# A change to a kernel

A Trainium2 kernel in Tile. Each change is traced through the code before it is run; then its result is given, and at the end why.

## The inputs

From the reference program:

~~~python
D_MODEL = 1024
BATCH = 1
SEQ = 512
DEPTH = 2
DEC_BATCH = 8
DEC_SEQ = 8
PAST_LEN = 256
PAGE_SIZE = 128
BRANCH_WIDTH = D_MODEL // 2
N_BRANCH = 3
S5_WIDTH = BRANCH_WIDTH
S5_GROUP = 16
S5_GROUPS = S5_WIDTH // S5_GROUP
S5_STATE = 64
FOX_HEAD_DIM = 64
FOX_HEADS = BRANCH_WIDTH // FOX_HEAD_DIM
FOX_WIDTH = FOX_HEADS * FOX_HEAD_DIM
Q_BLOCK = 128
SSD_WIDTH = BRANCH_WIDTH
SSD_HEAD_DIM = 64
SSD_HEADS = SSD_WIDTH // SSD_HEAD_DIM
SSD_GROUPS = 2
SSD_STATE = 128
SSD_CONV = 4
SSD_CHUNK = 128
SSD_CONV_DIM = SSD_WIDTH + 2 * SSD_GROUPS * SSD_STATE
D_IN = N_BRANCH * D_MODEL + S5_WIDTH + 3 * FOX_WIDTH + FOX_HEADS + SSD_WIDTH + SSD_CONV_DIM + SSD_HEADS
D_FF = ((8 * D_MODEL // 3 + 127) // 128) * 128
N_EXPERTS = 8
TOP_K = 2
D_FF_EXPERT = D_MODEL
N_DENSE = (DEPTH + 1) // 2
N_MOE = DEPTH // 2
ALPHA = (2 * DEPTH) ** 0.25
BETA = (8 * DEPTH) ** -0.25
LN_EPS = 1e-5
RMS_EPS = 1e-5
kernel_name = 'hybrid_s5_fox_ssd_decoder_step'
~~~

The reference program's inputs, by name, type and shape:

~~~text
x_prompt: float32 [1, 512, 1024]
x_sample: float32 [8, 8, 1024]
cache_k: float32 [2, 20, 128, 8, 64]
cache_v: float32 [2, 20, 128, 8, 64]
cache_logf: float32 [2, 20, 128, 8]
page_table: int32 [8, 2]
state_s5_re: float32 [2, 8, 32, 64]
state_s5_im: float32 [2, 8, 32, 64]
state_conv: float32 [2, 8, 3, 1024]
state_ssd: float32 [2, 8, 8, 64, 128]
w_in: float32 [2, 1024, 6672]
b_gate: float32 [2, 3, 1024]
b_fgate: float32 [2, 8]
s5_lam_re: float32 [2, 32, 64]
s5_lam_im: float32 [2, 32, 64]
s5_log_dt: float32 [2, 32]
s5_b_re: float32 [2, 32, 64, 16]
s5_b_im: float32 [2, 32, 64, 16]
s5_c_re: float32 [2, 32, 16, 64]
s5_c_im: float32 [2, 32, 16, 64]
s5_d: float32 [2, 512]
s5_w_glu: float32 [2, 512, 512]
s5_b_glu: float32 [2, 512]
ssd_conv_w: float32 [2, 4, 1024]
ssd_conv_b: float32 [2, 1024]
ssd_dt_bias: float32 [2, 8]
ssd_a_log: float32 [2, 8]
ssd_d: float32 [2, 8]
ssd_norm_w: float32 [2, 512]
w_branch_s5: float32 [2, 512, 1024]
w_branch_fox: float32 [2, 512, 1024]
w_branch_ssd: float32 [2, 512, 1024]
w_o: float32 [2, 1024, 1024]
ln1_g: float32 [2, 1024]
ln1_b: float32 [2, 1024]
ln2_g: float32 [2, 1024]
ln2_b: float32 [2, 1024]
ffn_w_gate: float32 [1, 1024, 2816]
ffn_w_up: float32 [1, 1024, 2816]
ffn_w_down: float32 [1, 2816, 1024]
moe_w_router: float32 [1, 1024, 8]
moe_b_router: float32 [1, 8]
moe_w_gate: float32 [1, 8, 1024, 1024]
moe_w_up: float32 [1, 8, 1024, 1024]
moe_w_down: float32 [1, 8, 1024, 1024]
~~~

## The kernel

This version passes the check below. Parts that the changes do not touch are left out, as marked.

~~~python
import math
from contextlib import ExitStack, nullcontext
import concourse.bass as bass
import concourse.tile as tile
from concourse import mybir
from concourse._compat import with_exitstack
F32 = mybir.dt.float32
F32R = mybir.dt.float32r
I32 = mybir.dt.int32
U32 = mybir.dt.uint32
AF = mybir.ActivationFunctionType
OP = mybir.AluOpType
AX = mybir.AxisListType
ET = mybir.EngineType
PSUM = bass.MemoryType.PSUM
DRAM = bass.MemoryType.DRAM
P = 128
D = 1024
NP_ = 512
NB, NS = 8, 8
T = NP_ + NB * NS
HF = T // 2
KT = D // P
# ... lines 24 to 26 left out
C_GATE, C_U, C_Q, C_K, C_V, C_FG, C_Z, C_XBC, C_DT = 0, 3072, 3584, 4096, 4608, 5120, 5128, 5640, 6664
DFF = 2816
NE, FE = 8, 1024
CAP = 176
# ... lines 31 to 43 stand in the diff
    act, dve, pool, pe, sp = nc.scalar, nc.vector, nc.gpsimd, nc.tensor, nc.sync
    consts = ctx.enter_context(tc.tile_pool(name="consts", bufs=1))
    wk = ctx.enter_context(tc.tile_pool(name="wk", bufs=2))
    ps = ctx.enter_context(tc.tile_pool(name="ps", bufs=1, space=PSUM))
    dr = ctx.enter_context(tc.tile_pool(name="dr", bufs=1, space=DRAM))
    xx = ctx.enter_context(ExitStack())
# ... lines 50 to 56 stand in the diff
        return U("A", shape, dt, name)
    def SW(name="s"):
        return U("S", [P, 512], F32, name)
    def phase(name, **bufs):
        st_ = ExitStack()
        cur["pool"] = st_.enter_context(tc.tile_pool(name=name, bufs=1, reuse_waits="tile"))
        cur["bufs"] = bufs
        return st_
    def W5(name="w"):
        return U("W", [P, 512], F32, name)
    def V5(name="v"):
        return wk.tile([P, 512], F32, name=name, tag="v5", bufs=4)
    def MM(n=HF, name="mm"):
        return ps.tile([P, 512], F32, name=name, tag="mm", bufs=2)
    def PX(name="px"):
        return ps.tile([P, 512], F32, name=name, tag="px", bufs=2)
    def PA(name="pa"):
        return ps.tile([P, 512], F32, name=name, tag="pa", bufs=1)
    def PF(name="pf"):
        return ps.tile([P, 512], F32, name=name, tag="pf", bufs=2)
    def P5(name="p5"):
        return ps.tile([P, 512], F32, name=name, tag="p5", bufs=1)
    def cp(out, in_):
        return act.activation(out, in_, AF.Copy)
    def mul(e, out, a, b):
        return e.tensor_tensor(out, a, b, op=OP.mult)
# ... lines 83 to 86 left out
    def stt(out, a, s, b, op0, op1):
        dve.scalar_tensor_tensor(out, a, s, b, op0=op0, op1=op1)
# ... lines 89 to 96 left out
    def bc(ap, axis, n):
        u = ap.unsqueeze(axis)
        shp = list(u.shape)
        shp[axis] = n
        return u.to_broadcast(shp)
    def dexp(out, x, n):
        ki_ = wk.tile([P, 80], I32, name="eki", bufs=1)
        f = wk.tile([P, 3, 80], F32, name="ef", bufs=1)
# ... lines 105 to 133 left out
    pidx = consts.tile([P, 1], I32, name="pidx")
    pool.iota(pidx, pattern=[[0, 1]], base=0, channel_multiplier=1)
    pb_i = consts.tile([P, 1], I32, name="pb_i")
    dve.tensor_scalar(pb_i, pidx, 3, None, op0=OP.arith_shift_right)
# ... lines 138 to 182 left out
    dve.tensor_scalar(me_i, pidx, 4, 1, op0=OP.arith_shift_right, op1=OP.bitwise_and)
# ... lines 184 to 193 left out
    sp.dma_start(out=pgt, in_=pt_flat.unsqueeze(0).to_broadcast([P, 16]))
    pgi = []
# ... lines 196 to 198 left out
        dve.tensor_tensor(t, t, pidx.to_broadcast([P, 16]), op=OP.add)
# ... lines 200 to 209 left out
        sp.dma_start(out=xt[:n], in_=src)
    def x_tr(i):
        n = P if i < 4 else 64
        xt = xts[i]
        for k0 in (0, 4):
            pt = (PX, PF)[k0 // 4]("xp")
            pv = pt.rearrange("p (k t) -> p k t", k=4)
            for k in range(4):
                tr(pv[:, k, :n], xt[:n, (k0 + k) * P:(k0 + k + 1) * P], n)
            s = slice(i * P, i * P + n)
            split(xh[:, k0:k0 + 4, s], xl[:, k0:k0 + 4, s], pv[:, :, :n])
# ... lines 221 to 223 left out
    def wload(src, c0, ncol, kt, after=None):
# ... lines 225 to 231 left out
        if after is not None:
            tc.add_manual_dep(i_.ins, after.ins.name, mybir.DependencyInfo(
                mybir.DependencyClass.Sync, mybir.DependencyReason.DATA), reason="gather first")
        return raw
    def wsplit(raw, ncol, kt, e=None):
        w = []
        for a in range(0, kt, 4):
            n = min(4, kt - a)
# ... lines 240 to 245 left out
            if e is None:
# ... lines 247 to 250 left out
            w.append((hi, lo))
        return w
    def mm3(outs, w, kt, x, sls, st=True, sp_=True, m=P):
        for o, s in zip(outs, sls):
            for k in range(kt):
                wh_, wl_ = w[k // 4]
# ... lines 257 to 263 stand in the diff
        for hs in (((0,), (1,)) if by_half else ((0, 1),)):
            for j in range(ncol // P):
                w = wsplit(first.pop(0) if first else wload(src, c0 + j * P, P, kt), P, kt)
                o = [MM()[:, :HF] for h in hs]
                mm3(o, w, kt, x, [HS[h] for h in hs])
# ... lines 269 to 271 left out
    KZ = [dr.tile([4, P, 256], F32, name=f"KZ{l}") for l in range(2)]
    KD = [dr.tile([4, P, 2, 512], F32, name=f"KD{l}") for l in range(2)]
    QD = [dr.tile([4, P, 2, 512], F32, name=f"QD{l}") for l in range(2)]
    VD = [dr.tile([4, P, 512], F32, name=f"VD{l}") for l in range(2)]
    XD = [dr.tile([8, P, T], F32, name=f"XD{l}") for l in range(2)]
    FD = [dr.tile([4, P, T], F32, name=f"FD{l}") for l in range(2)]
    YS = [dr.tile([4, P, T], F32, name=f"YS{l}") for l in range(2)]
    MD = [dr.tile([8, P, T], F32, name=f"MD{l}") for l in range(2)]
    GD = [dr.tile([24, P, T], F32, name=f"GD{l}") for l in range(2)]
    ZD = [dr.tile([4, P, T], F32, name=f"ZD{l}") for l in range(2)]
    CD = [dr.tile([P, 2, 16, 144], F32, name=f"CD{l}") for l in range(2)]
    BD = [dr.tile([P, 16, 2, P], F32, name=f"BD{l}") for l in range(2)]
    UD = [dr.tile([512, 576], F32, name=f"UD{l}") for l in range(2)]
    YD = [dr.tile([512, 576], F32, name=f"YD{l}") for l in range(2)]
    CTD = [dr.tile([8, 512], F32, name=f"CTD{l}") for l in range(2)]
    a8 = [consts.tile([P, 2, 8, 16], F32, name=f"a8{l}") for l in range(2)]
    def cmul(e, orr, oi, ar, ai, br_, bi, t):
        mul(e, orr, ar, br_)
        mul(e, t, ai, bi)
        sub(e, orr, orr, t)
# ... lines 292 to 298 stand in the diff
        for i, nm in enumerate(("s5_lam_re", "s5_lam_im")):
            sp.dma_start(out=lam[:, i, :].rearrange("p (a n) -> p a n", a=2),
                         in_=A[nm][l].rearrange("(a g) n -> g a n", a=2))
        ldt = wk.tile([P, 16], F32, name="ldt", bufs=1)
        for a in range(2):
            sp.dma_start(out=ldt[a * 64:(a + 1) * 64],
                         in_=A["s5_log_dt"][l, a * 16:(a + 1) * 16].unsqueeze(0).to_broadcast([64, 16]))
        dq = wk.tile([P, 4], F32, name="dq", bufs=1)
        dl = lamt[:4, 256:384]
# ... lines 308 to 320 stand in the diff
        bb = s5b[:, 0:512].rearrange("p (i g c) -> p i g c", i=2, g=16)
        cc = s5b[:, 512:1024].rearrange("p (i g c) -> p i g c", i=2, g=16)
        lr, li, dt, th, mag, kf, r, rc, wv, sn, cs, ar, ai, nr, den, qr, qi, t1 = [sm[:, i] for i in range(18)]
# ... lines 324 to 330 left out
        ki = wk.tile([P, 16], I32, name="ki", bufs=1)
# ... lines 332 to 337 left out
        stt(r, kf, -c1, th, OP.mult, OP.add)
        stt(r, kf, -c2, r, OP.mult, OP.add)
        stt(r, kf, -c3, r, OP.mult, OP.add)
        lim = 3.1415925
        for src, off, dst in ((r, 0.0, sn), (r, math.pi / 2, cs)):
# ... lines 343 to 367 left out
        def powers(t, i1):
            tmp = wk.tile([P, 4, 16], F32, name="ptmp", bufs=1)
            for s, n in ((1, 1), (2, 2), (4, 4)):
                o = i1 + s
                m = lambda q: bc(t[:, q, i1 + s - 1, :], 1, n)
                v = lambda q: t[:, q, i1:i1 + n, :]
                cmul(e, t[:, 0, o:o + n, :], t[:, 1, o:o + n, :], m(0), m(1), v(0), v(1), tmp[:, :n])
# ... lines 375 to 390 stand in the diff
        cp(s5b[:, 512:1024], pt)
        bbd = []
        for i in range(2):
            t_ = V5("bbd").rearrange("p (g a c) -> p g a c", g=16, a=2)
            pool.memset(t_, 0.0)
# ... lines 396 to 408 stand in the diff
            mul(en, o0, cr, pr_)
            mul(en, t_, ci, pi_)
            sub(en, o0, o0, t_)
            mul(en, o1, cr, pi_)
            mul(en, t_, ci, pr_)
            stt(o1, o1, -1.0, t_, OP.mult, OP.subtract)
# ... lines 415 to 427 stand in the diff
                    pe.matmul(pt[g * 32:(g + 1) * 32, 0:P], lhsT=bbd[i][:, q * 4 + g].rearrange("p a c -> p (a c)"),
                              rhs=ca[:, i, g, 0:8].rearrange("p t c -> p (t c)"), start=(i == 0), stop=(i == 1))
            kz = wk.tile([P, HF], F32, name="kz", tag="v288", bufs=4)
            pool.memset(kz[:, 0:P], 0.0)
# ... lines 432 to 437 stand in the diff
            for s in range(8):
                act.dma_start(out=uc[a][s * 16:(s + 1) * 16],
                              in_=UD[l].rearrange("(g c) (s k) -> s c g k", c=16, s=8)[7 - s, :, a * 16:(a + 1) * 16])
        V = [UA([P, 16, 73], name=f"V{i}") for i in range(2)]
        s5s = V5("s5s")
        s5f = V5("s5f")
        vs = [s5s[:, i * P:(i + 1) * P].rearrange("p (g b) -> p g b", g=16) for i in range(2)]
        h0 = [s5s[:, (2 + i) * P:(3 + i) * P] for i in range(2)]
        for i, nm in enumerate(("state_s5_re", "state_s5_im")):
            sh = wk.tile([P, HF], F32, name="sh", tag="v288", bufs=4)[:, 0:P]
            for a in range(2):
                act.dma_start(out=sh[:, a * 64:(a + 1) * 64],
                              in_=A[nm][l].rearrange("b (a g) n -> a b g n", a=2)[a])
# ... lines 451 to 455 left out
        for q in range(4):
            bm = UA([P, 4, 2, P], name="bmu")
            act.dma_start(out=bm, in_=BD[l][:, q * 4:q * 4 + 4])
            for i in range(2):
                pt = P5()
                pv = pt[:, :288].rearrange("p (g k) -> p g k", g=4)
# ... lines 462 to 495 left out
        for b in range(1, 8):
            C = [bc(V[i][:, :, 8 + b * 8], 2, 7) for i in range(2)]
# ... lines 498 to 531 left out
        for q in range(4):
# ... lines 533 to 540 left out
            for a in range(2):
                tu = tus[:, a:8:2]
                pt = P5()
                pv = pt[:, :288].rearrange("p (g k) -> p g k", g=4)
# ... lines 545 to 548 left out
                yv = yg[a][:, q * 4:q * 4 + 4, :]
# ... lines 550 to 598 left out
    def load_params(l):
        params_dma(l)
        params_tr(l)
    def params_dma(l):
        prow[l] = rows = V5("prow")[:104, 0:P]
        for nm, r0, n in (("b_gate", R_BG, 24), ("ln1_g", R_L1G, 8), ("ln1_b", R_L1B, 8), ("ln2_g", R_L2G, 8),
                          ("ln2_b", R_L2B, 8), ("ssd_conv_w", R_CW, 32), ("ssd_conv_b", R_CB, 8),
                          ("s5_b_glu", R_GLU, 4), ("ssd_norm_w", R_NW, 4)):
            s = A[nm][l]
            if len(s.shape) == 2:
                s = s.rearrange("a b -> (a b)")
            sp.dma_start(out=rows[r0:r0 + n], in_=s.rearrange("(r c) -> r c", c=P))
        for i, nm in enumerate(("b_fgate", "ssd_dt_bias", "ssd_a_log", "ssd_d")):
            sp.dma_start(out=tokp[l][:, i * 8:(i + 1) * 8], in_=A[nm][l].unsqueeze(0).to_broadcast([P, 8]))
    def params_tr(l):
        rows = prow[l]
        pt = PX()
        tr(pt[:, :104], rows, 104)
        cp(prm[l], pt[:, :104])
        dve.tensor_scalar(prm[l][:, R_BG:R_BG + 24], prm[l][:, R_BG:R_BG + 24], 0.5, None, op0=OP.mult)
        dve.tensor_scalar(prm[l][:, R_CW:R_CB + 8], prm[l][:, R_CW:R_CB + 8], 0.5, None, op0=OP.mult)
        dve.tensor_scalar(prm[l][:, R_NW:R_NW + 4], prm[l][:, R_NW:R_NW + 4], 0.5, None, op0=OP.mult)
# ... lines 621 to 627 stand in the diff
            if h == 0:
                us[j] = wk.tile([P, 8, 72], F32, name="us", tag="xp", bufs=4)
            ov = o.rearrange("p (k s) -> p s k", s=8)
            for a, b, k0 in (((0, 36, 8),), ((0, 28, 44), (28, 36, 0)))[h]:
                cp(us[j][:, :, k0:k0 + b - a], ov[:, :, a:b])
            if h == 1:
                i_ = pool.dma_start(out=UD[l][j * P:(j + 1) * P].rearrange("p (s k) -> p s k", s=8), in_=us[j])
                if j == 0:
                    S["late"] = i_
            for at, f in hooks:
                if (j, h) == at:
                    f()
        colblocks(A["w_in"][l], C_U, 512, 8, X, ev_u, by_half=True, first=first)
    def mixer(l):
        w_in = A["w_in"][l]
        raw = wload_fd(w_in)
        w = wsplit(raw, 16, 8)
        fd = wk.tile([16, T], F32, name="fd", tag="xp", bufs=4)
        o = [MM()[:16, :HF] for h in range(2)]
        mm3(o, w, 8, X, HS, m=16)
        for h in range(2):
            cp(fd[:, HS[h]], o[h])
        pt = PX()
        pv = pt[:, :80].rearrange("p (i c) -> p i c", c=16)
# ... lines 652 to 675 left out
        stt(ss[:, 2], ss[:, 2], 2.0, ss[:, 0], OP.mult, OP.mult)
        lf1 = lf.rearrange("p i a h -> p (i a h)")
        stt(lf1, lf1, 0.0, ss[:, 2], OP.max, OP.add)
# ... lines 679 to 681 left out
        S["lf"] = lf
        cs8 = wk.tile([P, 8, 24], F32, name="cs8", bufs=1)
        pt = PX()
        for j0 in (0, 4):
            cst = W5("cst")
            act.dma_start(out=cst[:24], in_=A["state_conv"][l].rearrange("b j c -> (b j) c")[:, j0 * P:j0 * P + 512])
            for j in range(4):
                tr(pt[:, (j0 + j) * 24:(j0 + j + 1) * 24], cst[:24, j * P:(j + 1) * P], 24)
        cp(cs8.rearrange("p a b -> p (a b)"), pt[:, :192])
# ... lines 691 to 700 stand in the diff
        fillers(l)
        y5 = s5_glu(l, *sg)
        yv = hilo(y5)
        fill_z(l, 4 - NZ[l], NZ[l])
        merge5(l, yv)
    def dense(src, c0, kt, x, hs=(0, 1)):
        w = wsplit(wload(src, c0, P, kt), P, kt)
        o = [MM()[:, :HF] for h in hs]
        mm3(o, w, kt, x, [HS[h] for h in hs])
        return o
    def kqv_fox(l, w_in):
        kS, qS = S["kS"], S["qS"] = [wk.tile([P, 4, 64], F32, name=n, bufs=1) for n in ("kS", "qS")]
        vn = S["vn"] = wk.tile([P, 512], F32, name="vn", bufs=1)
        pool.memset(vn[64:], 0.0)
        vS = wk.tile([P, HF], F32, name="vS", tag="h288", bufs=4)[:, 0:256].rearrange("p (j t) -> p j t", j=4)
        def tok(v, out, D_):
# ... lines 717 to 719 left out
            d = wk.tile([P, T], F32, name="tok", tag="xp", bufs=4)[:, 0:512]
# ... lines 721 to 724 left out
        def kqv(j):
            cs = slice(j * P, (j + 1) * P)
            ov = lambda oi: O[oi][l, 0].rearrange("(i p) h d -> p i (h d)", p=P)[:, :, cs]
            ts = []
# ... lines 729 to 754 left out
        pt = PF()
# ... lines 756 to 759 left out
        pt = PF()
# ... lines 761 to 814 left out
        for hp in range(4):
            if hp < 3:
                kqv(hp + 1)
            else:
                for t, d, oi in ((kS, wk.tile([P, T], F32, name="ks", tag="xp", bufs=4)[:64, 0:512], 9), (vS, vn[:64], 10)):
# ... lines 820 to 824 left out
            for h2 in range(2):
                for i in range(4):
                    pend.append(((hp, i, h2), front(hp, i, h2)))
                    if len(pend) > FLAG:
                        u_, r_ = pend.pop(0)
                        back(*u_, r_)
        for u_, r_ in pend:
            back(*u_, r_)
    def lag(units, front, back, n):
        pend = []
        for u in units:
            pend.append((u, front(*u)))
            if len(pend) > n:
                u_, r_ = pend.pop(0)
# ... lines 839 to 854 stand in the diff
                if l == 0:
                    pool.tensor_copy(lmv[64:, :, k, e], bc(ident[64:, 64:128].rearrange("p (s e q) -> p s e q", s=4, e=2)[:, :, e], 2, 2))
                pool.tensor_tensor(lmv[:64, :, k, e], l4[:, 2 * k:2 * k + 2].unsqueeze(1).unsqueeze(3).to_broadcast([64, 4, 2, 8]),
                                   bc(mq.rearrange("p (s e q) -> p s e q", s=4, e=2)[:, :, e], 2, 2), op=OP.mult)
        yt = U("ST", [P, 512], name="yfs")[:, 0:256].rearrange("p (k b q) -> p k b q", k=4, b=8)
        def front(bp):
# ... lines 861 to 865 left out
            for e in range(2):
                c0 = bp * 16 + e * 8
                dve.tensor_tensor(qbv[:, e, :, e], bc(qS[:, :, c0:c0 + 8], 2, 2),
                                  hm2.unsqueeze(1).unsqueeze(3).to_broadcast([P, 4, 2, 8]), op=OP.mult)
                for g in range(2):
                    dve.tensor_copy(lx[:, g, :, e],
                                    bc(lfp[:, bp * 4 + 2 * e + g].rearrange("p (k h) -> p k h", k=4), 3, 8))
            vpg = {}
            sc = PA()[:, :320]
# ... lines 875 to 956 left out
                xpt[j] = wk.tile([P, 603], F32, name="xp", tag="xp", bufs=4)
# ... lines 958 to 989 left out
    def ssd(l):
# ... lines 991 to 995 left out
        pt = PX()
# ... lines 997 to 1000 left out
        pt = PX()
# ... lines 1002 to 1014 left out
        def front(i):
            n = P if i < 4 else 64
            ts = slice(i * P, i * P + n)
# ... lines 1018 to 1056 left out
        def back(i, r_):
            XC, xdd, bt, yt = r_
            n = P if i < 4 else 64
            ts = slice(i * P, i * P + n)
# ... lines 1061 to 1133 left out
    def ssd_sample(l, adt, XC, xdd, bt, yo, h0s):
        adx = SW("adx")
        pool.tensor_copy(adx[:64].rearrange("p (h d) -> p h d", h=8), bc(adt[:64, 4, :], 2, 64))
        pt = PX()
# ... lines 1138 to 1142 left out
        for g in range(2):
# ... lines 1144 to 1154 left out
            for q in range(2):
# ... lines 1156 to 1167 left out
                for bh in range(2):
# ... lines 1169 to 1171 left out
                    mul(dve, hv, hv, bc(eto[:, hp, bh * 4:bh * 4 + 4], 2, P))
                    add(dve, hv, hv, pt.rearrange("p (b n) -> p b n", b=4))
                act.dma_start(out=hdst[hp], in_=t_)
    def wload_fd(w_in):
        raw = wt_([P, 8, P], F32, "wr")
# ... lines 1177 to 1188 stand in the diff
    def fill_z(l, j0, n):
        def ev_z(j, h, o):
            j += j0
            t_ = wk.tile([P, HF], F32, name="zt_", tag="h288", bufs=4)
            act.activation(t_, o, AF.Tanh, scale=0.5)
            stt(t_, t_, 1.0, o, OP.add, OP.mult)
            act.dma_start(out=ZD[l][j, :, HS[h]], in_=t_)
        if n:
# ... lines 1197 to 1239 stand in the diff
        for j in range(4):
            t = wk.tile([P, T], F32, name="yft", tag="xp", bufs=4)
            pool.dma_start(out=t, in_=FD[l][j])
            split(yh[j // 2][:, j % 2], yl[j // 2][:, j % 2], t)
        return YV(yh, yl)
    def hilo(y):
        yh = [UA([P, 2, T], F32R, name=f"yh{i}") for i in range(2)]
        yl = [UA([P, 2, T], F32R, name=f"yl{i}") for i in range(2)]
# ... lines 1248 to 1251 left out
    def xsum(h, j):
        t = U("XS", [P, HF], F32, name="xsum")
        add(dve if h else pool, t, xh[:, j, HS[h]].bitcast(F32), xl[:, j, HS[h]].bitcast(F32))
        return t
    def psum_(e, tiles, t):
        e.tensor_tensor(t, tiles[0], tiles[1], op=OP.add)
        for x in tiles[2:]:
            e.tensor_tensor(t, t, x, op=OP.add)
    class Norm:
# ... lines 1261 to 1267 left out
        def ready(self, j):
            R = self.R
# ... lines 1270 to 1277 left out
        def finish(self, pr, g0, b0, ecol, out, mid=None):
            R, h = self.R, self.h
# ... lines 1280 to 1288 left out
            pv = PX()
# ... lines 1290 to 1339 left out
    def ffn():
# ... lines 1341 to 1364 left out
        for c, (f0, f1) in enumerate(((0, 8), (8, 15), (15, NF))):
# ... lines 1366 to 1371 left out
            if r is None:
                r = [U("R", [P, 2, T], name=f"rf{i}") for i in range(4)]
            last = f1 == NF
            for hs in (((0,), (1,)) if last else ((0, 1),)):
                nrm = Norm(r, hs[0]) if last else None
                for j in range(8):
                    o = [MM()[:, :HF] for h in hs]
                    for a in range(f0, f1, 8):
                        b = min(a + 8, f1)
                        w = wsplit(wload(wd_[a * P:b * P], j * P, P, b - a), P, b - a)
                        mm3(o, w, b - a, (HV(0, a), HV(1, a)), [HS[h] for h in hs], st=(a == f0), sp_=(b == f1))
                    for h, o_ in zip(hs, o):
                        r_ = r[j // 2][:, j % 2, HS[h]]
                        if c == 0:
                            stt(r_, xsum(h, j), ALPHA, o_, OP.mult, OP.add)
                        else:
                            add(dve, r_, r_, o_)
                    if last:
                        nrm.ready(j)
# ... lines 1391 to 1397 stand in the diff
        mhl = [V2([U("M", [P, 2, T], F32R, name=f"m{q}{i}") for i in range(4)]) for q in "hl"]
        merge(l, yf, ys, mhl)
        mixer_out(l, mhl, out, done)
    with phase("mix0", **MA):
        for i in range(3):
            x_dma(i)
        uw = [wload(A["w_in"][0], C_U + j * P, P, 8) for j in range(2)]
        for i in (3, 4):
# ... lines 1406 to 1423 stand in the diff
    M = {}
    def route_init():
        M["wr"] = U("RW", [P, 8, 8], F32, name="rtw")
        pool.dma_start(out=M["wr"], in_=A["moe_w_router"][0].rearrange("(k p) e -> p k e", p=P))
# ... lines 1428 to 1435 stand in the diff
        M["sw"] = consts.tile([P, 2, 8], F32, name="rsw")
        M["io"] = io = U("W", [P, CAP], F32, name="io")
        pool.iota(io.bitcast(I32), pattern=[[1, CAP]], base=0, channel_multiplier=0)
        pool.tensor_copy(io, io.bitcast(I32))
        M["tl7"] = consts.tile([P, 2], F32, name="tl7")
    def route_prep():
        wb = U("RW", [P, 8, 8], F32, name="rtb")
        mul(dve, wb, M["wr"], bc(prm[1][:, R_L1B:R_L1B + 8], 2, 8))
        mul(dve, M["wr"], M["wr"], bc(prm[1][:, R_L1G:R_L1G + 8], 2, 8))
        pt = PX()
# ... lines 1446 to 1448 left out
    def route_mid(h, o, rs):
        if not h:
            M["lg"] = wk.tile([P, T], F32, name="lg", tag="xp", bufs=4)
        mul(dve, M["lg"][:8, HS[h]], o, rs[:8])
# ... lines 1453 to 1467 left out
    def route():
        sc = U("C", [P, 640], name="rsc")
        pt = PX()
        L = sc[:, 0:40].rearrange("p (a b) -> p a b", a=5)
# ... lines 1472 to 1482 left out
        ef = sc[:, 120:130].rearrange("p (a b) -> p a b", a=2)
# ... lines 1484 to 1494 left out
        pt = PX()
# ... lines 1496 to 1499 left out
        rp = sc[:, 378:388].rearrange("p (a b) -> p a b", a=2)
# ... lines 1501 to 1509 left out
        pl = PX()
        n_ = 0
        for c in range(2):
            for i in range(5):
                s_ = wk.tile([P, CAP], F32R, name="rsel", tag="h288", bufs=4)
                (dve, dve)[i % 2].tensor_scalar(s_, io, rp[:, c, i:i + 1], None, op0=OP.is_equal)
                pe.matmul(pl[:8, 0:CAP], lhsT=oht[:, c, i], rhs=s_, start=(n_ == 0), stop=(n_ == 9))
                n_ += 1
        ps_ = sc[:8, 440:440 + CAP]
        dve.tensor_copy(ps_, pl[:8, 0:CAP])
        pl = PX()
        for q in range(2):
            tr(pl[:CH_, q * 8:q * 8 + 8], ps_[:, q * CH_:(q + 1) * CH_], 8)
        tl = M["tl"]
        dve.tensor_scalar(tl[:CH_].rearrange("p q e -> p (q e)"), pl[:CH_, 0:16], -1.0, 0.0, op0=OP.add, op1=OP.max)
        M["tlx"] = dve.tensor_copy(M["tl7"][:CH_], pl[:CH_, 7:16:8])
        mc = sc[:, 425:426]
        dve.tensor_reduce(mc, pt[:, 64:72], axis=AX.X, op=OP.max)
        last_ = dve.tensor_copy(M["mci"][:, 0:1], mc)
        with tc.issue_after(last_.ins):
            dve.tensor_copy(M["mci"][:, 1:], pt[:, 64:72])
# ... lines 1531 to 1540 stand in the diff
            dexp(de, de, 5)
# ... lines 1542 to 1559 stand in the diff
            pool.indirect_dma_start(out=M["sw"][:CH_, q, e:e + 1], out_offset=None, in_=WT,
                                    in_offset=bass.IndirectOffsetOnAxis(ap=M["tw"][:CH_, q, e:e + 1], axis=0))
    def gather(tl0, tl1, tag="G"):
        g0, g1 = U(tag, [P, D], name="g0"), U(tag, [P, D], name="g1")
        pool.indirect_dma_start(out=g0[:CH_], out_offset=None, in_=X1D,
                                in_offset=bass.IndirectOffsetOnAxis(ap=tl0, axis=0))
        M["g1"] = pool.indirect_dma_start(out=g1[:CH_], out_offset=None, in_=X1D,
                                          in_offset=bass.IndirectOffsetOnAxis(ap=tl1, axis=0))
        return g0, g1
    def tokens(g):
        xe = U("XE", [P, 8, 2, CAP], F32R, name="xe")
        g0, g1 = g
        for k in range(0, 8, 2):
            pt = PX()
            pv = pt[:, :2 * CAP].rearrange("p (k t) -> p k t", k=2)
            for q in range(2):
                for i, g_ in enumerate((g0, g1)):
                    tr(pv[:, q, i * CH_:(i + 1) * CH_], g_[:CH_, (k + q) * P:(k + q + 1) * P], CH_)
            M["xs", k] = split(xe[:, k:k + 2, 0], xe[:, k:k + 2, 1], pv)
        return xe
    def expert(e, xe, dst, hook=None, pre=(), hold=(), last=None, defer=False, sw=None):
# ... lines 1581 to 1591 left out
            t = wk.tile([P, CAP], F32, name=name, tag="h288", bufs=4)
# ... lines 1593 to 1596 left out
        for f in range(8):
# ... lines 1598 to 1607 left out
            u_ = both(ou, "eu")
# ... lines 1609 to 1613 left out
        def back(j, y_):
# ... lines 1615 to 1623 left out
            if dst:
                dve.tensor_scalar(y1[:CH_, js], pt[:CH_, P:2 * P], sw[:CH_, 1], None, op0=OP.mult)
            else:
                act.activation(y1[:CH_, js], pt[:CH_, P:2 * P], AF.Copy, scale=sw[:CH_, 1])
                for q, y in enumerate((y0, y1)):
                    stt(yl[q][:CH_, js], pt[:CH_, q * P:(q + 1) * P], sw[:CH_, q], y[:CH_, js].bitcast(F32),
                        OP.mult, OP.subtract)
        def front(j):
            w = wsplit(wload(wd_, j * P, P, 8), P, 8)
            o = (MM, PF)[j % 2]()[:, :2 * CAP]
            mm2(o, w, he)
            if hook:
                hook(j, (y0, y1), None if dst else yl)
# ... lines 1637 to 1640 left out
            if j:
                back(j - 1, p_)
        def finish():
# ... lines 1644 to 1650 stand in the diff
        return (y0, y1), yl if not dst else None
    def overflow():
        cnt = nc.values_load(M["mci"][0:1, 0:1], min_val=0, max_val=T)
        with tc.If(cnt > CAP):
            dve.memset(M["warm"][:, 0:1], 1.0)
            z = U("CX", [P, D], name="tlz")[:, 0:NE * LT // P].bitcast(I32)
            dve.memset(z, 0)
            pool.dma_start(out=TL.rearrange("(p c) o -> p (c o)", p=P), in_=z)
            for c in range(2):
                for i in range(5):
                    n = P if i < 4 else 64
                    off = bass.IndirectOffsetOnAxis(ap=M["rows"][:n, 0, c, i:i + 1], axis=0)
                    pool.indirect_dma_start(out=TL, out_offset=off, in_=tokid[:n, i:i + 1], in_offset=None)
            z = U("CX", [P, D], name="yoz")
            pool.memset(z, 0.0)
            for i in range(0, NE * NOV * CAP, P):
                (sp, act)[i // P % 2].dma_start(out=YO[i:i + P], in_=z)
            with tc.For_i(0, NE) as e:
                for c in range(NOV):
                    ne = nc.values_load(M["mci"][0:1, bass.ds(e + 1, 1)], min_val=0, max_val=T)
                    with tc.If(ne > (c + 1) * CAP):
                        ti = wk.tile([P, 2], I32, name="ti", bufs=1)
                        r0 = e * LT + (c + 1) * CAP
                        for q in range(2):
                            pool.dma_start(out=ti[:CH_, q:q + 1], in_=TL[bass.ds(r0 + q * CH_, CH_)])
                        expert(e, tokens(gather(ti[:CH_, 0:1], ti[:CH_, 1:2], "CX")),
                               (YO, e * (NOV * CAP) + c * CAP))
            for i in range(5):
                n = P if i < 4 else 64
                xt = U("CX", [P, D], name="cx")
                sp.dma_start(out=xt[:n], in_=X1D[i * P:i * P + n])
# ... lines 1682 to 1701 stand in the diff
        pool.tensor_copy(io, io.bitcast(I32))
        for q in range(2):
            dve.tensor_scalar(sl[:CH_, q], io[:CH_], M["tl7"][:CH_, q:q + 1], None, op0=OP.is_equal)
        M["sl"] = sl
    CH = (slice(0, 512), slice(512, 768), slice(768, 1024))
    def csum(i, c, yy):
        n = P if i < 4 else 64
        xt = M["cx", i]
        pt = (PF if c == 0 or i % 2 else MM)()[:n, 0:CH[c].stop - CH[c].start]
        for q in range(2):
            for v in yy:
                pe.matmul(pt, lhsT=M["sl"][:CH_, q, i * P:i * P + n], rhs=v[q][:CH_, CH[c]],
                          start=(q == 0 and v is yy[0]), stop=(q == 1 and v is yy[1]))
        if c == 0:
            M["cbs", i] = wk.tile([P, 4, 6], F32, name="cbs", bufs=5)
        add(dve, xt[:n, CH[c]], pt, xt[:n, CH[c]])
        for u in range(CH[c].start, CH[c].stop, 256):
            dve.bn_stats(M["cbs", i][:n, u // 256], xt[:n, u:u + 256])
# ... lines 1720 to 1727 left out
    def combine(yy):
# ... lines 1729 to 1731 left out
        for i in range(5):
            n = P if i < 4 else 64
            xt = M["cx", i]
# ... lines 1735 to 1756 left out
    with phase("moe", XE=2, HE=2, G=4, YT=2, CX=5):
# ... lines 1758 to 1763 left out
        with tc.issue_after(M["pl"].ins), tc.issue_after(M["x1"].ins), tc.issue_after(M["tlx"].ins):
            pre = [(lambda w: lambda: w)(wsplit(x, P, 8, pool if i < NPP else None)) for i, x in enumerate(pre[:NPS])] + \
# ... lines 1766 to 1772 left out
        def wsplit2(x):
            with tc.issue_after(M["xs", 2].ins):
                return wsplit(x, P, 8)
        xe_ = {}
        def ahead(e):
            def hook(j, y, yl):
                if j == 1 and e < NE - 1:
                    slot_weights(e + 1)
                if e == NE - 1:
                    combine_part(j, y, yl)
                elif j == 4:
# ... lines 1784 to 1799 stand in the diff
        combine(yy)
_INS = ['x_prompt', 'x_sample', 'cache_k', 'cache_v', 'cache_logf', 'page_table', 'state_s5_re', 'state_s5_im',
        'state_conv', 'state_ssd', 'w_in', 'b_gate', 'b_fgate', 's5_lam_re', 's5_lam_im', 's5_log_dt', 's5_b_re',
        's5_b_im', 's5_c_re', 's5_c_im', 's5_d', 's5_w_glu', 's5_b_glu', 'ssd_conv_w', 'ssd_conv_b', 'ssd_dt_bias',
# ... lines 1804 to 1809 left out
def kernel(**inputs):
# ... lines 1811 to 1816 left out
    arrays, ins = {}, {}
    for name in _INS:
        a = _np.ascontiguousarray(inputs[name])
        arrays[f"in_{name}_dram"] = a
        ins[name] = nc.dram_tensor(f"in_{name}_dram", a.shape, _mybir.dt.from_np(a.dtype), kind="ExternalInput").ap()
# ... lines 1822 to 1826 left out
~~~

## The check

Each version is built for the chip and then run in the instruction-level simulator with its race detector on. The run must end, and the outputs must be finite and agree with the reference within bounds. A version can fail by a data race, a semaphore race, a deadlock, NaN or inf, wrong values, a read of memory that it has not written, or a refusal by the build. The simulator fills memory that was never written with NaN and refuses most reads of bytes that still belong to an earlier tile. Tile gives a tile its slot at its first write; tiles of one tag take their slots in the order in which the code first writes them, while other ready work may be reordered; a deadlock over slots is found when the kernel is built.

## Change 1, to the kernel above

~~~diff
--- before.py
+++ after.py
@@ -31,13 +31,13 @@
 CH_ = CAP // 2
 NOV = -(-(576 - CAP) // CAP)
 LT = (NOV + 1) * CAP
-ZR = (NE - 1) * CAP
 FLAG, SLAG, ZLAG = 3, 1, 1
 CD_ = 768
 NPRE, NPS, NPP = 5, 2, 1
 LAGE = 1
 NZ = (1, 1)
-SPILL = ((0,), (0,))
+SPILL = ((0, 1), (0,))
+GLEAD = 3
 @with_exitstack
 def decoder_step(ctx, tc, A, O):
     nc = tc.nc
@@ -50,7 +50,7 @@
     xp_ = xx.enter_context(tc.tile_pool(name="xx", bufs=1))
     wp = xx.enter_context(tc.tile_pool(name="wp", bufs=2))
     ctx.enter_context(tc.manual_schedule(engines={ET.SP}))
-    cur = {}
+    cur, S = {}, {}
     def U(tag, shape, dt=F32, name="u"):
         return cur["pool"].tile(shape, dt, name=name, tag=tag, bufs=cur["bufs"][tag])
     def UA(shape, dt=F32, name="u"):
@@ -257,7 +257,7 @@
                 a = k % 4
                 pe.matmul(o, lhsT=wh_[:, a, :m], rhs=x[0][:, k, s], start=(st and k == 0), stop=False)
                 pe.matmul(o, lhsT=wh_[:, a, :m], rhs=x[1][:, k, s], start=False, stop=False)
-                pe.matmul(o, lhsT=wl_[:, a, :m], rhs=x[0][:, k, s], start=False, stop=(sp_ and k == kt - 1))
+                S["mm"] = pe.matmul(o, lhsT=wl_[:, a, :m], rhs=x[0][:, k, s], start=False, stop=(sp_ and k == kt - 1))
     HS = (slice(0, HF), slice(HF, T))
     def colblocks(src, c0, ncol, kt, x, evac, by_half=False, first=()):
         first = list(first)
@@ -292,7 +292,7 @@
         mul(e, oi, ar, bi)
         mul(e, t, ai, br_)
         add(e, oi, oi, t)
-    def s5_prep(l):
+    def s5_steps(l):
         e = dve
         lamt = V5("lam")
         lam = lamt[:16, 0:256].rearrange("p (i n) -> p i n", i=2)
@@ -308,13 +308,27 @@
         dv = A["s5_d"][l].rearrange("(a q g c) -> a q g c", a=2, q=4, g=4)
         for a in range(2):
             sp.dma_start(out=dl.rearrange("p (g a c) -> p g a c", g=4, a=2)[:, :, a], in_=dv[a])
+        bl = V5("bl").rearrange("p (i g c) -> p i g c", i=2, c=16)
+        for i, nm in enumerate(("s5_b_re", "s5_b_im")):
+            for a in range(2):
+                sp.dma_start(out=bl[a * 64:(a + 1) * 64, i], in_=A[nm][l, a * 16:(a + 1) * 16].rearrange("g n c -> n g c"))
+        cl = V5("cl").rearrange("p (i g c) -> p i g c", i=2, g=2)
+        for i, nm in enumerate(("s5_c_re", "s5_c_im")):
+            for a in range(2):
+                sp.dma_start(out=cl[:, i, :, a * 64:(a + 1) * 64],
+                             in_=A[nm][l, a * 16:(a + 1) * 16].rearrange("(h g) c n -> (g c) h n", h=2))
+        yield
         pt = P5()
         for i in range(2):
             tr(pt[:, i * 16:(i + 1) * 16], lam[:, i, :], 16)
         tr(pt[:, 32:36], dl, 4)
         s5a = UA([P, 1152], name="s5a")
         s5b = UA([P, 1152], name="s5b")
-        s5t = U("R" if l else "A", [P, 1152], name="s5t")
+        if l:
+            s5t = U("R", [P, 1152], name="s5t")
+            s5u = s5t[:, 576:1088]
+        else:
+            s5t, s5u = U("K", [P, 2, 512], name="s5t").rearrange("p a b -> p (a b)"), U("Q", [P, 512], name="s5u")
         sm = s5a[:, 0:384].rearrange("p (a g) -> p a g", g=16)
         pw = s5a[:, 384:672].rearrange("p (i t g) -> p i t g", i=2, t=9)
         t256 = s5t[:, 0:256].rearrange("p (g c) -> p g c", g=16)
@@ -375,16 +389,7 @@
         powers(pw, 1)
         e.tensor_copy(a8[l][:, :, 0, :], pw[:, :, 8, :])
         powers(a8[l], 0)
-        bl = V5("bl").rearrange("p (i g c) -> p i g c", i=2, c=16)
-        for i, nm in enumerate(("s5_b_re", "s5_b_im")):
-            for a in range(2):
-                sp.dma_start(out=bl[a * 64:(a + 1) * 64, i], in_=A[nm][l, a * 16:(a + 1) * 16].rearrange("g n c -> n g c"))
         cmul(e, bb[:, 0], bb[:, 1], bc(qr, 2, 16), bc(qi, 2, 16), bl[:, 0], bl[:, 1], t256)
-        cl = V5("cl").rearrange("p (i g c) -> p i g c", i=2, g=2)
-        for i, nm in enumerate(("s5_c_re", "s5_c_im")):
-            for a in range(2):
-                sp.dma_start(out=cl[:, i, :, a * 64:(a + 1) * 64],
-                             in_=A[nm][l, a * 16:(a + 1) * 16].rearrange("(h g) c n -> (g c) h n", h=2))
         pt = P5()
         for i in range(4):
             tr(pt[:, i * P:(i + 1) * P], cl[:, i // 2, i % 2, :], P)
@@ -396,13 +401,15 @@
             for a in range(2):
                 pool.tensor_copy(t_[a * 64:(a + 1) * 64, :, a], bb[a * 64:(a + 1) * 64, i])
             bbd.append(t_)
-        for q in range(4):
+        yield
+        cb = {}
+        def tables(q):
             gs = slice(q * 4, q * 4 + 4)
             ca = UA([P, 2, 4, 9, 16], name="ca")
             bm = UA([P, 2, 4, 8, 16], name="bm")
             en = dve
             t_ = s5t[:, 0:576].rearrange("p (g t c) -> p g t c", g=4, t=9)
-            t2_ = s5t[:, 576:1088].rearrange("p (g t c) -> p g t c", g=4, t=8)
+            t2_ = s5u.rearrange("p (g t c) -> p g t c", g=4, t=8)
             cr, ci = bc(cc[:, 0, gs], 2, 9), bc(cc[:, 1, gs], 2, 9)
             pr_, pi_ = [bc(pw[:, i, :, gs].rearrange("p t g -> p g t"), 3, 16) for i in range(2)]
             o0, o1 = ca[:, 0], ca[:, 1]
@@ -415,13 +422,24 @@
             cmul(dve if l else pool, bm[:, 0], bm[:, 1], pr_[:, :, 0:8], pi_[:, :, 0:8],
                  bc(bb[:, 0, gs], 2, 8), bc(bb[:, 1, gs], 2, 8), t2_)
             pool.dma_start(out=CD[l][:, :, gs, :], in_=ca.rearrange("p i g t c -> p i g (t c)"))
-            bo = UA([P, 4, 2, P], name="bo")
+            cb[q] = ca, bm
+        def products(q):
+            gs = slice(q * 4, q * 4 + 4)
+            ca, bm = cb.pop(q)
+            bo = UA([P, 4, 2, P], name="bo") if l else None
             for i in range(2):
                 pt = P5()
                 for g in range(4):
                     tr(pt[:, g * P:(g + 1) * P], bm[:, i, g].rearrange("p s c -> p (s c)"), P)
-                cp(bo[:, :, i, :], pt.rearrange("p (g c) -> p g c", g=4))
-            pool.dma_start(out=BD[l][:, gs], in_=bo)
+                pv = pt.rearrange("p (g c) -> p g c", g=4)
+                if l:
+                    cp(bo[:, :, i, :], pv)
+                else:
+                    bo = W5("bo").rearrange("p (g c) -> p g c", g=4)
+                    cp(bo, pv)
+                    pool.dma_start(out=BD[l][:, gs, i], in_=bo)
+            if l:
+                pool.dma_start(out=BD[l][:, gs], in_=bo)
             pt = P5()
             for g in range(4):
                 for i in range(2):
@@ -432,6 +450,14 @@
             cp(kz[:, P + 16:2 * P], pt[:, 16:P])
             stt(kz[:, P:P + 16], id16, dq[:, q:q + 1], pt[:, 0:16], OP.mult, OP.add)
             pool.dma_start(out=KZ[l][q], in_=kz[:, 0:256])
+        for q in range(4):
+            tables(q)
+            yield
+            products(q)
+            yield
+    def s5_prep(l):
+        for _ in s5_steps(l):
+            pass
     def s5_scan_and_out(l):
         uc = [UA([P, 16, 72], name=f"uc{i}") for i in range(2)]
         for a in range(2):
@@ -621,7 +647,6 @@
         dve.tensor_scalar(bglu[l], prm[l][:, R_GLU:R_GLU + 4], 0.5, None, op0=OP.mult)
         dexp(tokp[l][:, 16:24], tokp[l][:, 16:24], 8)
         dve.tensor_scalar(tokp[l][:, 16:24], tokp[l][:, 16:24], -1.0, None, op0=OP.mult)
-    S = dict(nc=nc)
     def u_proj(l, hooks=(), first=()):
         us = {}
         def ev_u(j, h, o):
@@ -691,10 +716,15 @@
         S["cs8"] = cs8
         if l:
             u_proj(l)
+        else:
+            for j in range(8):
+                gate_out(l, 0, j)
+                if j % 2:
+                    with tc.issue_after(S["mm"].ins):
+                        next(s5g)
+                    next(s5g, None)
         conv(l, w_in)
         ssd(l)
-        if l == 0:
-            s5_prep(0)
         kqv_fox(l, w_in)
         sg = s5_scan_and_out(l)
         fox_sample(l)
@@ -839,16 +869,20 @@
                 back(*u_, r_)
         for u_, r_ in pend:
             back(*u_, r_)
+    lfps = {}
+    def gather_logs(l):
+        lfps[l] = lfp = wk.tile([P, 16, 8], F32, name="lfp", bufs=2)
+        clf = A["cache_logf"].rearrange("l n p h -> (l n p) h")
+        for i in range(16):
+            pool.indirect_dma_start(out=lfp[:, i, :], out_offset=None, in_=clf,
+                                    in_offset=bass.IndirectOffsetOnAxis(ap=pgi[l][:, i:i + 1], axis=0))
     def fox_sample(l):
         kS, qS, vn = S["kS"], S["qS"], S["vn"]
         lf = S["lf"]
-        lfp = wk.tile([P, 16, 8], F32, name="lfp", bufs=1)
-        clf = A["cache_logf"].rearrange("l n p h -> (l n p) h")
+        lfp = lfps[l]
         ck = A["cache_k"].rearrange("l n p h d -> (l n p) (h d)")
         cv = A["cache_v"].rearrange("l n p h d -> (l n p) (h d)")
         off = lambda i: bass.IndirectOffsetOnAxis(ap=pgi[l][:, i:i + 1], axis=0)
-        for i in range(16):
-            pool.indirect_dma_start(out=lfp[:, i, :], out_offset=None, in_=clf, in_offset=off(i))
         l4 = lf[:64, 4, 0, :]
         for k in range(4):
             for e in range(2):
@@ -1177,12 +1211,17 @@
         for i, c in enumerate((C_FG, C_DT)):
             sp.dma_start(out=raw[:, :, i * 8:(i + 1) * 8], in_=w_in[:, c:c + 8].rearrange("(k p) c -> p k c", p=P))
         return raw
-    def gate(l, br_, j, tag=None):
+    def gtile(tags=None):
+        if tags:
+            return [U(q, [P, HF], F32, name="gt") for q in tags]
+        t = wk.tile([P, T], F32, name="gt", tag="xp", bufs=4)
+        return [t[:, HS[h]] for h in range(2)] + [t]
+    def gate_out(l, br_, j):
+        act.dma_start(out=GD[l][br_ * 8 + j], in_=gate(l, br_, j)[2])
+    def gate(l, br_, j, tags=None):
         o = dense(A["w_in"][l], br_ * 1024 + j * P, 8, X)
-        t = []
+        t = gtile(tags)
         for h in range(2):
-            t.append(U(tag, [P, HF], F32, name="gt") if tag else
-                     wk.tile([P, HF], F32, name="gt", tag="h288", bufs=4))
             c0 = R_BG + br_ * 8 + j
             act.activation(t[h], o[h], AF.Tanh, scale=0.5, bias=prm[l][:, c0:c0 + 1])
         return t
@@ -1197,43 +1236,49 @@
             colblocks(A["w_in"][l], C_Z + j0 * P, n * P, 8, X, ev_z)
     def fillers(l):
         for br_ in SPILL[l]:
-            for j in range(8):
-                for h, t in enumerate(gate(l, br_, j)):
-                    act.dma_start(out=GD[l][br_ * 8 + j, :, HS[h]], in_=t)
+            for j in range(8 if l or br_ else 0):
+                gate_out(l, br_, j)
         fill_z(l, 0, 4 - NZ[l])
-    def gated(l, br_, j, yv):
+    def gated(l, br_, j, yv, t):
         wb = A[("w_branch_s5", "w_branch_fox", "w_branch_ssd")[br_]][l]
-        tag = "GT" if br_ else None
-        if br_ in SPILL[l]:
-            t = []
-            for h in range(2):
-                t.append(U(tag, [P, HF], F32, name="gt") if tag else
-                         wk.tile([P, HF], F32, name="gt", tag="h288", bufs=4))
-                pool.dma_start(out=t[h], in_=GD[l][br_ * 8 + j, :, HS[h]])
-        else:
-            t = gate(l, br_, j, tag)
         o = dense(wb, j * P, 4, yv)
         for h in range(2):
             stt(t[h], t[h], 1.0, o[h], OP.add, OP.mult)
         return t
     def merge5(l, yv):
         for j in range(8):
-            t = gated(l, 0, j, yv)
-            for h in range(2):
-                act.dma_start(out=MD[l][j, :, HS[h]], in_=t[h])
+            t = gtile()
+            pool.dma_start(out=t[2], in_=GD[l][j])
+            act.dma_start(out=MD[l][j], in_=gated(l, 0, j, yv, t)[2])
     def merge(l, yf, ys, mhl):
+        seq = [(2, j) for j in range(8)] if 1 in SPILL[l] else \
+            [(1, 0), (1, 1), (1, 2)] + [x for j in range(5) for x in ((1, j + 3), (2, j))] + [(2, 5), (2, 6), (2, 7)]
+        ready = {}
+        def gates(n):
+            while seq and len(ready) < n:
+                u = seq.pop(0)
+                ready[u] = gate(l, *u, ("GT", "GT"))
         def front(j):
             m5 = wk.tile([P, T], F32, name="m5", tag="xp", bufs=4)
             pool.dma_start(out=m5, in_=MD[l][j])
-            t = gated(l, 1, j, yf)
+            if 1 in SPILL[l]:
+                t = gtile(("XS", "SQ"))
+                for h in range(2):
+                    pool.dma_start(out=t[h], in_=GD[l][8 + j, :, HS[h]])
+            else:
+                gates(GLEAD)
+                t = ready.pop((1, j))
+            t = gated(l, 1, j, yf, t)
             for h in range(2):
                 add(dve, m5[:, HS[h]], m5[:, HS[h]], t[h])
             return m5
         def back(j, m5):
-            t = gated(l, 2, j, ys)
+            gates(GLEAD)
+            t = gated(l, 2, j, ys, ready.pop((2, j)))
             for h in range(2):
                 add(dve, m5[:, HS[h]], m5[:, HS[h]], t[h])
                 split(mhl[0][:, j, HS[h]], mhl[1][:, j, HS[h]], m5[:, HS[h]])
+        gates(GLEAD)
         lag([(j,) for j in range(8)], front, back, 3)
     def load_yf(l):
         yh, yl = [[U("C", [P, 2, T], F32R, name=f"yf{q}{i}") for i in range(2)] for q in "hl"]
@@ -1391,7 +1436,7 @@
                 if last:
                     nrm.finish(prm[0], R_L2G, R_L2B, 0, to_x)
     MA = dict(A=7, K=1, Q=1, V=1, S=5, SR=7, ST=2, T=3, W=4, CB=2, YO=3)
-    MB = dict(C=8, M=8, W=2, L=2, RW=2, XS=3, SQ=3, GT=4)
+    MB = dict(C=8, M=8, W=2, L=2, RW=2, XS=3, SQ=3, GT=6)
     def mixer_end(l, out, done=None):
         yf = load_yf(l)
         ys = gate_z(l, A["w_in"][l])
@@ -1406,18 +1451,20 @@
             x_dma(i)
         for i in range(3):
             x_tr(i)
-        u_proj(0, (((0, 0), lambda: x_tr(3)), ((1, 0), lambda: x_tr(4)), ((2, 0), lambda: params_dma(0)),
-                   ((0, 1), lambda: params_tr(0))), uw)
+        gather_logs(0)
+        s5g = s5_steps(0)
+        u_proj(0, (((0, 0), lambda: x_tr(3)), ((1, 0), lambda: x_tr(4)), ((1, 0), lambda: params_dma(0)),
+                   ((2, 0), lambda: next(s5g)), ((0, 1), lambda: params_tr(0)), ((1, 1), lambda: next(s5g)), ((3, 1), lambda: next(s5g))), uw)
         mixer(0)
     with phase("mix0b", **MB):
         mixer_end(0, to_x)
     with phase("ffn", A=5, H=10, R=4, L=2, XS=2, SQ=3):
         load_params(1)
         s5_prep(1)
+        gather_logs(1)
         ffn()
     X1D = dr.tile([T, D], F32, name="X1D")
-    X1C = dr.tile([T, D], F32, name="X1C")
-    YB = dr.tile([ZR + 1, D], F32, name="YB")
+    X1C = dr.tile([T + CAP, D], F32, name="X1C")
     WT = dr.tile([T * NE, 1], F32, name="WT")
     YO = dr.tile([NE * NOV * CAP, D], F32, name="YO")
     TL = dr.tile([NE * LT, 1], I32, name="TL")
@@ -1428,8 +1475,12 @@
         brt = consts.tile([P, 8], F32, name="brt")
         pool.dma_start(out=brt, in_=A["moe_b_router"][0].unsqueeze(0).to_broadcast([P, 8]))
         M["brt"] = brt
-        M["rows"] = consts.tile([P, 3, 2, 5], I32, name="rrow")
-        M["wts"] = consts.tile([P, 4, 2, 5], F32, name="rwt")
+        M["rows"] = consts.tile([P, 2, 2, 5], I32, name="rrow")
+        M["wts"] = consts.tile([P, 2, 2, 5], F32, name="rwt")
+        M["ts"] = consts.tile([P, 2, 8], I32, name="rts")
+        M["sl1"] = consts.tile([P, 2], F32, name="rsl1")
+        for q in range(2):
+            dve.tensor_scalar(M["sl1"][:, q:q + 1], pidx, T + 1.0 + q * CH_, None, op0=OP.add)
         M["tl"] = consts.tile([P, 2, 8], I32, name="rtl")
         M["mci"] = consts.tile([P, 1 + NE], I32, name="rmci")
         M["tw"] = consts.tile([P, 2, 8], I32, name="rtw8")
@@ -1531,10 +1582,14 @@
             rows, wts = M["rows"], M["wts"]
             tq = sc[:, 400:410].rearrange("p (a b) -> p a b", a=2)
             stt(rows[:, 0], ef, float(LT), rp, OP.mult, OP.add)
-            dve.tensor_scalar(wts[:, 1], rp, float(CAP), None, op0=OP.is_lt)
-            dve.tensor_scalar(wts[:, 2], rp, float(CAP), None, op0=OP.is_ge)
+            dve.tensor_scalar(wts[:, 1], rp, float(CAP), None, op0=OP.is_ge)
             dve.tensor_scalar(tq, rp, float(-CAP), 0.0, op0=OP.add, op1=OP.max)
-            stt(rows[:, 2], ef, float(NOV * CAP), tq, OP.mult, OP.add)
+            stt(rows[:, 1], ef, float(NOV * CAP), tq, OP.mult, OP.add)
+            v_ = pl[:CH_, 0:16]
+            u_ = sc[:CH_, 440:456]
+            stt(u_.rearrange("p (q e) -> p q e", q=2), v_.rearrange("p (q e) -> p q e", q=2), 0.0, bc(M["sl1"][:CH_], 2, 8),
+                OP.is_equal, OP.mult)
+            stt(M["ts"][:CH_].rearrange("p q e -> p (q e)"), v_, -1.0, u_, OP.add, OP.add)
             wt = wts[:, 0]
             de = sc[:, 410:415]
             sub(dve, de, mx[:, :, 1], mx[:, :, 0])
@@ -1542,18 +1597,13 @@
             dve.tensor_scalar(wt[:, 0], de, 1.0, ALPHA, op0=OP.add, op1=OP.mult)
             dve.reciprocal(wt[:, 0], wt[:, 0])
             mul(dve, wt[:, 1], de, wt[:, 0])
-            mul(dve, wts[:, 2], wts[:, 2], wt)
+            mul(dve, wts[:, 1], wts[:, 1], wt)
             for c in range(2):
                 mul(dve, tmp[:, c], oh[:, c], bc(wt[:, c], 2, 8))
             add(dve, tmp[:, 0], tmp[:, 0], tmp[:, 1])
             wtv = WT.rearrange("(t e) o -> t (e o)", e=8)
             act.dma_start(out=wtv[0:512].rearrange("(i p) e -> p i e", p=P), in_=tmp[:, 0, 0:4])
             act.dma_start(out=wtv[512:T], in_=tmp[:64, 0, 4])
-            dve.tensor_scalar(wts[:, 3], ef, NE - 1.0, None, op0=OP.is_lt)
-            mul(dve, wts[:, 1], wts[:, 1], wts[:, 3])
-            stt(tq, ef, float(CAP), rp, OP.mult, OP.add)
-            stt(tq, tq, float(-ZR), wts[:, 1], OP.add, OP.mult)
-            dve.tensor_scalar(rows[:, 1], tq, float(ZR), None, op0=OP.add)
             stt(M["tw"][:CH_], tl[:CH_], 8.0, bc(e8f[:CH_], 1, 2), OP.mult, OP.add)
     def slot_weights(e):
         for q in range(2):
@@ -1644,7 +1694,11 @@
             back(7, r_)
             if dst:
                 for q, y in enumerate((y0, y1)):
-                    act.dma_start(out=dst[0][bass.ds(dst[1] + q * CH_, CH_)], in_=y[:CH_])
+                    if sw is None:
+                        act.dma_start(out=dst[0][bass.ds(dst[1] + q * CH_, CH_)], in_=y[:CH_])
+                    else:
+                        pool.indirect_dma_start(out=X1C, in_=y[:CH_], in_offset=None, compute_op=OP.add,
+                                                out_offset=bass.IndirectOffsetOnAxis(ap=M["ts"][:CH_, q, e:e + 1], axis=0))
         if defer:
             return finish
         finish()
@@ -1682,20 +1736,14 @@
                 for c in range(2):
                     gt = U("CX", [P, D], name="cg")
                     pool.indirect_dma_start(out=gt[:n], out_offset=None, in_=YO,
-                                            in_offset=bass.IndirectOffsetOnAxis(ap=M["rows"][:n, 2, c, i:i + 1], axis=0))
-                    stt(xt[:n], gt[:n], M["wts"][:n, 2, c, i:i + 1], xt[:n], OP.mult, OP.add)
+                                            in_offset=bass.IndirectOffsetOnAxis(ap=M["rows"][:n, 1, c, i:i + 1], axis=0))
+                    stt(xt[:n], gt[:n], M["wts"][:n, 1, c, i:i + 1], xt[:n], OP.mult, OP.add)
                 sp.dma_start(out=X1C[i * P:i * P + n], in_=xt[:n])
     def combine_start():
-        rows = M["rows"]
         for i in range(5):
             n = P if i < 4 else 64
             M["cx", i] = xt = U("CX", [P, D], name="cx")
-            sp.dma_start(out=xt[:n], in_=X1C[i * P:i * P + n])
-        for c in range(2):
-            for i in range(5):
-                n = P if i < 4 else 64
-                pool.indirect_dma_start(out=M["cx", i][:n], out_offset=None, in_=YB, compute_op=OP.add,
-                                        in_offset=bass.IndirectOffsetOnAxis(ap=rows[:n, 1, c, i:i + 1], axis=0))
+            pool.dma_start(out=xt[:n], in_=X1C[i * P:i * P + n])
         sl = U("HE", [P, 2, T], F32R, name="sl")
         io = wk.tile([P, T], F32, name="io", tag="xp", bufs=4)
         pool.iota(io.bitcast(I32), pattern=[[1, T]], base=1, channel_multiplier=0)
@@ -1784,16 +1832,13 @@
                     xe_[e + 1] = tokens(nxt)
             return hook
         fin = None
-        z = U("CX", [P, D], name="zr")
-        pool.memset(z[:1], 0.0)
-        pool.dma_start(out=YB[ZR:ZR + 1], in_=z[:1])
         for e in range(NE):
             xe = xe_[e] if e else tokens(nxt)
             if e == 0:
                 slot_weights(0)
             if e < NE - 1:
                 nxt = gather(*tls(e + 1))
-            fin = expert(e, xe, (YB, e * CAP) if e < NE - 1 else None, ahead(e),
+            fin = expert(e, xe, True if e < NE - 1 else None, ahead(e),
                          pre if e == 0 else (), hold if e == 0 else (),
                          fin if e < NE - 1 else (lambda f=fin: (f(), combine_start())), e < NE - 1, M["sw"][:, :, e:e + 1])
         yy = fin
~~~

### Trace

1. Hunks in diff order.
- Constants: `ZR` goes; `SPILL` becomes `((0, 1), (0,))`; `GLEAD = 3`.
- `S` is created early, and `mm3` stores `S["mm"]`.
- `s5_prep` becomes generator `s5_steps`. The `bl`/`cl` loads move up (tag v5). For l=0 `s5t`/`s5u` move to tags K and Q. The q loop splits into `tables` and `products`; `bo` for l=0 moves to tag W.
- `mixer(0)` emits branch-0 gates and steps the generator.
- `lfp` moves to `gather_logs`, bufs 2.
- `gate` uses one xp tile or two GT tiles; `merge` runs gates ahead; GT goes from 4 to 6.
- `YB` is removed. `X1C` grows to T+CAP rows, and experts scatter-add into it through `M["ts"]`.
- `rows`/`wts` shrink; `combine_start` loads X1C only.

2. Generator count. Yields: one after the loads, one after `bbd`, then two per q, 10 in all. `colblocks` with `by_half` runs h=0 j=0..3, then h=1 j=0..3. Hooks call `next` at (2,0), (1,1) and (3,1), so the third call runs `tables(0)`. In `mixer`, j=1 runs products(0) and tables(1); j=3 products(1) and tables(2); j=5 products(2) and tables(3). At j=7 products(3) runs to its yield, and `next(s5g, None)` ends the generator without an exception. KZ, CD, BD and a8 are all written before `s5_scan_and_out(0)`. Layer 1 drains the same generator through `s5_prep(1)`.

3. Are v5's four slots enough? `params_dma(0)` at (1,0) takes prow; the first step at (2,0) takes lam, bl, cl: four. `params_tr(0)` at (0,1) reads prow before the second step at (1,1). There `lam` is transposed, `bl` is consumed by `cmul`, `cl` by four `tr` calls, and only then are two `bbd` tiles written. Slots come free through reads that depend on neither bbd. In layer 1 `load_params(1)` precedes `s5_prep(1)`, giving the same order.

4. Tag A: s5a, s5b, then ca, bm per q. `cb.pop(q)` happens before `tables(q+1)`, so four are live for l=0 and five with `bo` for l=1, against A=7 and A=5. K is `[P, 2, 512]`, 1024 columns; the printed views reach 576, and the part formerly at 576:1088 is now the 512-column Q tile. K=1 and Q=1 only make later users wait for the tables, which depend on nothing from those users.

5. `products` at l=0: `bo = W5("bo")` is [P,4,128] after rearrange, and `BD[l][:, gs, i]` is [P,4,128]. `cp` writes it before the DMA. The layout matches the read `BD[l][:, q*4:q*4+4]`. P5 has one bank, and each `pt` is evacuated by `cp` before the next.

6. `with tc.issue_after(S["mm"].ins)` adds order edges to the PE instructions of that step behind the gate's last matmul, which is earlier in the trace. No backward edge arises. `S` was formerly `dict(nc=nc)`; no printed line reads `S["nc"]`.

7. Gate spill. `gate_out(0, 0, j)` needs `prm[0]`, written by `params_tr(0)` in the u_proj hooks. It fills both halves of an xp tile and stores [P,T] to `GD[l][br_*8+j]`. `fillers(0)` skips br 0 through `range(8 if l or br_ else 0)` and does br 1; `fillers(1)` does br 0. All 24 GD rows that are later loaded were written: 0..7 in both layers, and 8..15 in layer 0.

8. Run-ahead in `merge`, l=1. seq is (1,0),(1,1),(1,2),(1,3),(2,0),(1,4),(2,1) ... (1,7),(2,4),(2,5),(2,6),(2,7). With lag 3, consumption is front 0..3, back 0, front 4, back 1, ..., front 7, back 4, 5, 6, 7: the same order. At trip 0 three units are ready, six GT tiles. front(1) adds (1,3), whose slots come from (1,0), already consumed by front(0)'s `add`. At the end seq is empty and three remain for backs 5, 6, 7. No pop misses. For l=0 seq holds only br 2, and br 1 is loaded into XS and SQ, which MB declares with 3 each. xp holds at most four `m5` tiles, with no gate tile among them.

9. Space: GT adds 2 × 288 × 4 = 2304 bytes in MB and `lfp` 512 bytes; the pool total cannot be formed from the printed lines.

10. `gather_logs(0)` runs before u_proj from `pgi`, built in the prologue; `lfps[1]` takes the second buffer during ffn. Both fill all 16 columns before `fox_sample`.

11. Routing. `v_ = pl[:CH_, 0:16]` is the last `pl`, holding token+1, or 0 for an empty slot. The first stt has one PSUM input and gives `(v == 0) * sl1`; the second gives `v - 1 + u`. An empty slot becomes T + p + q·88, from 576 to 751, and X1C has 576 + 176 = 752 rows. Filled slots give their token. Hence every index of one scatter is distinct, as the Trainium skill requires for an indirect accumulate. `u_` overlaps `ps_` in `sc[440:456]`, but `ps_` is read by the earlier `tr` calls and that order is tracked. `rows[:, 1]` and `wts[:, 1]` now carry the overflow values, and both readers use index 1.

12. `expert(..., True if e < NE-1 ...)`: `dst[0]` is touched only when `sw is None`. The overflow call passes no `sw`, so it keeps the YO store. How `back` handles a missing `sw` is in left-out lines. Loop experts pass `M["sw"]`, and experts 0..6 scatter y from SBUF through the Pool queue, the queue the DMA page of the Trainium skill names for accumulation.

13. Can two scatters lose an addition? That skill page warns that accumulates must wait for earlier ones on the same bytes. All target the Tile-owned tensor X1C, so a write after a write gets a wait. `combine_start` is called as `(f(), combine_start())`, so expert 6's scatter is traced before X1C is loaded. Experts 0..6 contribute there, expert 7 through `csum`: each once.

14. Are the sink rows 576..751 initialised? No printed line writes them; the former X1C ended at T. With 1152 assignments over 8 experts the mean fill is 144 of 176, so sinks are hit. An accumulate reads its destination, so those rows hold NaN and remain NaN. Does that reach anything? `combine_start` reads `X1C[i*P:i*P+n]`, rows 0..575 only, and token rows are hit only by filled slots. An add is per element, so no NaN crosses a row. Whether the DMA's own destination read counts as an unwritten read is not settled by the code; this stays the open risk.

15. Removing the `YB[ZR]` zero row takes away only its reader, the gather-add in `combine_start`. Expert weights for empty slots come from token 0 and are finite, and for experts 0..6 their results land in sinks.

16. Weighing: slots, generator order, gate order, index ranges and sums all close. The riskiest new access is the scatter-add into X1C. Unique sink indices and the reads limited to rows 0..575 keep it harmless to the outputs, while a strict treatment of the NaN sink rows would be the first failure. A pass is forecast, with that reservation.

Verdict before the run: it passes the check (chance of passing: 62 in 100).

### Result

The version passed the check. It also gave the right result on a Trainium2 chip.

## Why change 1 passed

A near version deadlocked:

~~~text
DeadlockException: Deadlock detected!
Tile sh_17326 (needed by I-17327, InstDMACopy from kernel.py::477) is waiting for a slot of tag 'v288' of pool 'wk' (bufs=4); all of that tag's slots are held by kz_9205, kz_9248, kz_9291, kz_9319.
Tile p5_9189 (needed by I-9190, InstMatmult from kernel.py::204) is waiting for a slot of tag 'p5' (without tag= or offset=, a tile's tag is its name) of pool 'ps' (bufs=1); all of that tag's slots are held by p5_9183.
Tile bm_9168 (needed by I-9175, InstTensorTensor from kernel.py::82) is waiting for a slot of tag 'A' of pool 'ffn' (bufs=5); all of that tag's slots are held by bm_9153, ca_9152, ca_9167, s5a_9013, s5b_9014.
[cut]
~~~

From that version to this one:

~~~diff
--- before.py
+++ after.py
@@ -454,8 +454,6 @@
             tables(q)
             yield
-            if q:
-                products(q - 1)
-                yield
-        products(3)
+            products(q)
+            yield
     def s5_prep(l):
         for _ in s5_steps(l):
@@ -722,5 +720,7 @@
             for j in range(8):
                 gate_out(l, 0, j)
-                with tc.issue_after(S["mm"].ins):
+                if j % 2:
+                    with tc.issue_after(S["mm"].ins):
+                        next(s5g)
                     next(s5g, None)
         conv(l, w_in)
@@ -1455,5 +1455,5 @@
         s5g = s5_steps(0)
         u_proj(0, (((0, 0), lambda: x_tr(3)), ((1, 0), lambda: x_tr(4)), ((1, 0), lambda: params_dma(0)),
-                   ((0, 1), lambda: params_tr(0)), ((1, 1), lambda: next(s5g)), ((1, 1), lambda: next(s5g))), uw)
+                   ((2, 0), lambda: next(s5g)), ((0, 1), lambda: params_tr(0)), ((1, 1), lambda: next(s5g)), ((3, 1), lambda: next(s5g))), uw)
         mixer(0)
     with phase("mix0b", **MB):
~~~

The tightest place is tag `"A"` in phase `ffn`, where `A=5` serves layer 1. `s5a` and `s5b` stay live. One q adds `ca` and `bm`, and for `l` set `bo` is also a `UA` tile, making five of five. It fits because `products(q)` directly follows `tables(q)`: the reads that release `ca` and `bm` stand in the code before the next q's `ca` is written, and none of them waits for a tile of the next q.

The near version ran `tables(q)` and then `products(q - 1)`. Its message shows the five slots held by `s5a_9013`, `s5b_9014`, `ca_9152`, `bm_9153` and `ca_9167`, with `bm_9168` waiting. `bm_9153` is released only by the transposes in `products(0)`. The first set fills `p5_9183`, whose `cp` goes into `bo`. The second set needs `p5_9189`, but tag `p5` has one slot, still held by `p5_9183`. `bo` is likely the unprinted link: under the stated tag-order rule its first write queues behind that of `bm_9168`, so the wait closes on itself. The `v288` line, where `sh_17326` waits on four `kz` tiles, is likely downstream.

For layer 0, `A=7` and `bo` in tag `W` left room. The rule comes from the stated check and the message; the counts come from the code.

The trace in hindsight. Step 4 decided it: "five with `bo` for l=1", against `A=5`, with `cb.pop(q)` before `tables(q+1)`. Recounted, it is exact: `s5a`, `s5b`, `ca`, `bm`, `bo`. Step 5 is false where "each `pt` is evacuated by `cp` before the next": the `pt` for `kz` is also read by `stt(kz[:, P:P+16], ...)`. The ten yields, the gate order of step 8, 2304 and 512 bytes, and rows 576 to 751 recount correctly. Steps 10 and 12 lean partly on left-out lines. Step 14's open doubt is settled as far as the check goes: the accumulate into the sink rows was not refused. Whether a left-out line writes those rows is not shown. The chip also gave the right result.

To carry over. When a generator is split into a producing and a consuming step, count the live tiles of each shared tag in every phase that runs it, including a staging tile of the same tag. A consumer lagging one trip needs slots for the next trip's tiles too, and tag order can put its staging tile behind them.
